# A change to a kernel

A Trainium2 kernel in Tile for eight cores. Each change is traced through the code before it is run; then its result is given, and at the end why.

## The inputs

From the reference program:

~~~python
D_MODEL = 2048
BATCH = 1
SEQ = 256
DEPTH = 2
N_EVEN = (DEPTH + 1) // 2
N_ODD = DEPTH // 2
EPS = 1e-6
A_HEADS = 8
A_QK_DIM = 64
A_V_DIM = 2 * A_QK_DIM
A_QK_WIDTH = A_HEADS * 2 * A_QK_DIM
A_WIDTH = A_HEADS * A_V_DIM
ROPE_THETA = 500000.0
ROPE_DIM = A_QK_DIM // 4
Q_BLOCK = 128
B_GROUPS = 8
B_GROUP_DIM = 128
B_WIDTH = B_GROUPS * B_GROUP_DIM
B_CHUNK = 128
EVEN_IN = 2 * A_QK_WIDTH + A_WIDTH + 2 * B_WIDTH
EVEN_OUT = A_WIDTH + B_WIDTH
C_EXPAND = 128
C_HEADS = D_MODEL // C_EXPAND
C_DK = C_EXPAND
C_DV = D_MODEL // C_HEADS
C_WIDTH = C_HEADS * C_DK
C_CHUNK = 64
ODD_IN = 5 * C_WIDTH
FFN_HIDDEN = ((8 * D_MODEL // 3 + 255) // 256) * 256
kernel_name = "hybrid_diffattn_gmlp_hgrn2_encoder"
_first_inputs = setup_float32
_narrow_inputs = setup_float32
~~~

The reference program's inputs, by name, type and shape, before any split over the cores:

~~~text
x: bfloat16 [1, 256, 2048]
mix_norm: bfloat16 [2, 2048]
even_w_in: bfloat16 [1, 2048, 5120]
even_w_out: bfloat16 [1, 2048, 2048]
diff_lq1: bfloat16 [1, 64]
diff_lk1: bfloat16 [1, 64]
diff_lq2: bfloat16 [1, 64]
diff_lk2: bfloat16 [1, 64]
diff_subln: bfloat16 [1, 128]
gmlp_ln_g: bfloat16 [1, 1024]
gmlp_ln_b: bfloat16 [1, 1024]
gmlp_w_s: bfloat16 [1, 8, 128, 128]
gmlp_b_s: bfloat16 [1, 8, 128]
hgrn_w_in: bfloat16 [1, 2048, 10240]
hgrn_w_out: bfloat16 [1, 2048, 2048]
hgrn_lower_bounds: bfloat16 [2, 2, 2048]
hgrn_g_norm: bfloat16 [1, 2048]
ffn_norm: bfloat16 [2, 2048]
ffn_w_gate: bfloat16 [2, 2048, 5632]
ffn_w_up: bfloat16 [2, 2048, 5632]
ffn_w_down: bfloat16 [2, 5632, 2048]
final_norm: bfloat16 [2048]
~~~

## The kernel

This version passes the check below. Parts that the changes do not touch are left out, as marked.

~~~python
import math
import ml_dtypes
import numpy as np
import concourse.bass as bass
from concourse import mybir
ALL = ("core_a", "core_b", "hbm")
GROUPS = [list(range(8))]
EPS = 1e-6
D = 2048
def input_shard_spec():
    return {
        "even_w_out": (None, None, ALL),
# ... lines 13 to 24 left out
def _constants():
# ... lines 26 to 31 left out
    rope = np.stack([c16, s16]).transpose(2, 0, 1, 3).reshape(128, 64).astype(np.float32)
# ... lines 33 to 38 left out
def kernel(tc, ins, outs):
    nc = tc.nc
    bf, f32, u32 = mybir.dt.bfloat16, mybir.dt.float32, mybir.dt.uint32
    A = mybir.ActivationFunctionType
    O = mybir.AluOpType
    X = mybir.AxisListType.X
# ... lines 45 to 54 left out
    ):
        def bank(shape=(128, 512), dt=f32):
            return pp.tile(list(shape), dt, tag="bank", name="bank", bufs=7)
        def tbank():
            return bank((128, 1024), bf)
        def b4(name, shape, dt):
            return sp.tile(list(shape), dt, name=name, tag="b4", bufs=5)
        def c2(name, shape, dt):
            return sp.tile(list(shape), dt, name=name, tag="c2", bufs=8)
        def c1(name, shape, dt):
            return sp.tile(list(shape), dt, name=name, tag="c1", bufs=13)
        def ra(name, shape):
            return wp.tile(list(shape), bf, name=name, tag="ra", bufs=10)
        def rb(name):
            return wp.tile([128, 16, 256], bf, name=name, tag="rb", bufs=4)
        stream = []
        FREE = 6
        DEPTH = 3
        def wload(dst, src):
            dma = nc.sync.dma_start(out=dst, in_=src)
            if len(stream) >= FREE:
                tc.add_manual_dep(dma.ins, stream[-DEPTH].ins.name, SYNC, reason="pace")
            stream.append(dma)
        x_sb = [b4(f"x_sb{t}", [128, 2048], bf) for t in range(2)]
        for t in range(2):
            for q in range(2):
                wload(x_sb[t][:, q * 1024:(q + 1) * 1024], ins["x"][0, t * 128:(t + 1) * 128, q * 1024:(q + 1) * 1024])
        mk = sp.tile([128, 4, 128], bf, name="mk")
        nc.scalar.dma_start(out=mk[:, 0, :], in_=masks_d[:, 0:128])
        pra = sp.tile([16, 128], bf, name="pra")
# ... lines 85 to 99 stand in the diff
        w_u = ra("w_u", [128, 16, 128])
        for q in range(2):
            w0_sec(w_u[:, q * 8:q * 8 + 8, :], 3, q * 8, 8)
        rope = sp.tile([128, 2, 2, 16], f32, name="rope")
        nc.scalar.dma_start(out=rope[:].rearrange("p a b c -> p (a b c)"), in_=rope_d[:, :])
        NP = 16
        prow = sp.tile([NP, 128], bf, name="prow")
        nc.scalar.dma_start(out=prow[0:4, :], in_=ins["ffn_norm"][:, :].rearrange("l (a b) -> (l a) b", b=128))
        nc.scalar.dma_start(out=prow[4:5, :], in_=ins["gmlp_b_s"][0, :, :])
        nc.scalar.dma_start(out=prow[5:6, :], in_=ins["diff_subln"][0:1, :])
        nc.scalar.dma_start(out=prow[6:8, :], in_=ins["hgrn_g_norm"][0, :].rearrange("(a b) -> a b", b=128))
        nc.scalar.dma_start(out=prow[8:16, :], in_=ins["hgrn_lower_bounds"][:, :, :].rearrange("d l (a b) -> (d l a) b", b=128))
        ws = sp.tile([128, 128], bf, name="ws")
        nc.scalar.dma_start(out=ws[:], in_=ins["gmlp_w_s"][0, 0, :, :])
        prow1 = sp.tile([1, 512], bf, name="prow1")
        nc.scalar.dma_start(out=prow1[:, 0:128], in_=ins["gmlp_ln_g"][0:1, :])
# ... lines 116 to 122 stand in the diff
        xres = sp.tile([128, 2, 256], bf, name="xres")
        nc.sync.dma_start(out=xres[:], in_=ins["x"][0, :, :].rearrange("(t p) d -> p t d", p=128)[:, :, bass.ds(pid * 256, 256)])
        def load_cols(name, key, l=0):
            w = rb(name)
# ... lines 127 to 150 left out
        ident = mk[:, 0, :]
        wbank = pp.tile([128, 512], f32, tag="warm", name="warm", bufs=1)
        onesb = sp.tile([1, 128], bf, name="onesb")
        nc.gpsimd.memset(onesb[:], 1.0)
        def warm(n):
            for _ in range(n):
                nc.tensor.matmul(wbank[:, :], ident, mk[:].rearrange("p a b -> p (a b)"), start=True, stop=True)
# ... lines 158 to 162 left out
        QT, KT = {}, {}
        for B in LV:
            QT[B] = sp.tile([128, 4, 128], bf, name=f"QT{B}")
            KT[B] = sp.tile([128, 4, 128], bf, name=f"KT{B}")
            nc.gpsimd.memset(QT[B][:], 0.0)
            nc.gpsimd.memset(KT[B][:], 0.0)
        def rstd_of(ss, scale, n=1):
            v = sp.tile([128, n], f32, name="rv", tag=f"rv{n}", bufs=4)
            nc.vector.tensor_scalar(out=v[:], in0=ss, scalar1=scale, scalar2=EPS, op0=O.mult, op1=O.add)
            r = sp.tile([128, n], f32, name="rs", tag=f"rs{n}", bufs=6)
            nc.gpsimd.tensor_tensor(out=r[:], in0=v[:], in1=mhalf[:, 0:n], op=O.pow)
            return r
        junk = sp.tile([128, 256], bf, name="junk")
        jbig = b4("jbig", [128, 2048], bf)
        ssx = sp.tile([128, 2], f32, name="ssx")
        pps = tbank()
# ... lines 179 to 181 left out
        xT = [b4(f"xT{q}", [128, 8, 256], bf) for q in range(2)]
        for t in range(2):
            nc.scalar.activation(out=jbig[:], in_=x_sb[t][:], func=A.Square, accum_out=ssx[:, t:t + 1])
            for q in range(2):
                tp = tbank()
                for i in range(8):
                    k = q * 8 + i
                    nc.tensor.transpose(tp[:, i * 128:(i + 1) * 128], x_sb[t][:, k * 128:(k + 1) * 128], ident)
                nc.vector.tensor_tensor(
                    out=xT[q][:, :, t * 128:(t + 1) * 128],
                    in0=tp[:].rearrange("p (a b) -> p a b", b=128),
                    in1=gmx[:, q * 8:(q + 1) * 8].unsqueeze(2).to_broadcast([128, 8, 128]), op=O.mult)
# ... lines 194 to 233 stand in the diff
        nc.vector.tensor_reduce(out=lsum[:], in_=lpr[:].rearrange("p (a b) -> p a b", a=2), axis=X, op=O.add)
        lexp = sp.tile([128, 2], f32, name="lexp")
# ... lines 236 to 329 stand in the diff
                cc.wait_inc(cc.sems[0], inc, acquire=[dst[:]])
        def gtile(t):
            return sp.tile([128, 8, 258], bf, name="gat", tag=f"gat{t}", bufs=2)
        def ptile(t):
            return sp.tile([128, 258], bf, name="pay", tag=f"pay{t}", bufs=2)
        def stat_col(pay):
            return pay[:, 256:258].bitcast(f32)
        def gstat_rstd(g):
            s = sp.tile([128, 1], f32, name="gss", tag="gss", bufs=4)
# ... lines 339 to 363 stand in the diff
            nc.tensor.transpose(tp[:, 0:128], oa[:, t, :], ident)
            nc.tensor.transpose(tp[:, 128:256], ob[:, t, :], ident)
            nc.vector.tensor_scalar(out=pay[:, 0:128], in0=tp[:, 0:128], scalar1=subln8[:], scalar2=None, op0=O.mult)
            nc.scalar.copy(out=pay[:, 128:256], in_=tp[:, 128:256])
            nc.gpsimd.memset(stat_col(pay), 0.0)
            allgather(g, pay, t)
            mg.append(g)
        wo0 = load_cols("wo0", "even_w_out")
        wg0 = [load_gu(0, "ffn_w_gate", g) for g in range(4)]
        wu0 = [load_gu(0, "ffn_w_up", g) for g in range(4)]
        wd0 = [load_d(0, n) for n in range(2)]
        pps = tbank()
        nc.tensor.transpose(pps[:, 0:2], prm[:, :], ident[0:2, 0:2])
        nc.vector.tensor_copy(out=par[:, 16:18], in_=pps[:, 0:2])
        pl = par[:, 8:16].rearrange("p (d l h) -> p d l h", d=2, l=2)
        ldiff = sp.tile([128, 2, 2], f32, name="ldiff")
        nc.vector.tensor_tensor(out=ldiff[:], in0=pl[:, :, 1, :], in1=pl[:, :, 0, :], op=O.subtract)
        lbt = sp.tile([128, 4], f32, name="lbt")
        nc.scalar.activation(out=lbt[:], in_=ldiff[:].rearrange("p d h -> p (d h)"), func=A.Tanh, scale=0.5)
        fs = sp.tile([128, 4], f32, name="fs")
        nfs = sp.tile([128, 4], f32, name="nfs")
        fb = sp.tile([128, 4], f32, name="fb")
        nc.vector.tensor_scalar(out=fs[:], in0=lbt[:], scalar1=-0.25, scalar2=0.25, op0=O.mult, op1=O.add)
# ... lines 387 to 403 stand in the diff
                self.hg, self.sg, self.rs, self.hT = hg, [None, None], [None, None], [None, None]
            def proj(self, t, w):
                bs = [bank(), bank()]
                for k in range(16):
                    for n in range(2):
                        nc.tensor.matmul(bs[n][:, 0:352], self.hg[t][:, k // 2, (k % 2) * 128:(k % 2 + 1) * 128], w[k // 4][:, k % 4, n * 352:(n + 1) * 352], start=(k == 0), stop=(k == 15))
                return bs
            def gate(self, t, w):
                self.rs[t] = gstat_rstd(self.hg[t])
                bs = self.proj(t, w)
                self.sg[t] = sp.tile([128, 704], bf, name="sg", tag="sg", bufs=2)
                for n in range(2):
                    nc.scalar.activation(out=self.sg[t][:, n * 352:(n + 1) * 352], in_=bs[n][:, 0:352], func=A.Silu, scale=self.rs[t][:])
            def up(self, t, w):
                bs = self.proj(t, w)
# ... lines 419 to 427 stand in the diff
                for k in range(2):
                    nc.tensor.transpose(tp[0:96, 512 + k * 128:640 + k * 128], hid[:, 512 + k * 96:608 + k * 96], ident)
# ... lines 430 to 438 stand in the diff
                        nc.tensor.matmul(b[:, :], self.hT[t][0:kp, k * 128:(k + 1) * 128], wd[n][0:kp, k, :], start=(k == 0), stop=(k == 5))
                    dst = snd[:, 2 * n:2 * n + 2, :].rearrange("p a b -> p (a b)")
                    if n % 2:
# ... lines 442 to 450 stand in the diff
            for s in range(8):
                nc.tensor.matmul(b[:, 0:256], ident, rcv[:, s, :], start=(s == 0), stop=(s == 7))
# ... lines 453 to 470 stand in the diff
            for c in range(2):
                for k in range(16):
                    nc.tensor.matmul(b[:, (off + c) * 128:(off + c + 1) * 128], w[:, k, c * 128:(c + 1) * 128],
                                     g[:, k // 2, (k % 2) * 128:(k % 2 + 1) * 128], start=(k == 0), stop=(k == 15))
        def proj_tok(g, w):
            b = bank()
# ... lines 477 to 479 left out
        def rep(a, n):
            return a[:].unsqueeze(1).to_broadcast([128, n, 128])
        vt = sp.tile([128, 2, 256], bf, name="vt")
# ... lines 483 to 485 left out
        def scan_proj(t, g):
            o = Scan()
            o.g, o.t = g, t
            o.bf_ = bank()
# ... lines 490 to 492 left out
        def scan_rstd(o):
            o.r = gstat_rstd(o.g)
            o.dg = c1("dg", [128, 128], f32)
            nc.vector.tensor_scalar(out=o.dg[:], in0=identf[:], scalar1=o.r[:], scalar2=None, op0=O.mult)
        def scan_spread(o):
            b = bank()
# ... lines 499 to 518 stand in the diff
            lf = c2("lf", [128, 4, 128], f32)
            C = sp.tile([128, 4, 130], f32, name="C", tag="C", bufs=2)
            nc.gpsimd.memset(C[:, :, 0:2], 0.0)
            nc.scalar.preload_act_table_set("natural_log_exp_and_others")
            for n in range(4):
                nc.scalar.activation(out=lf[:, n, :], in_=o.sf[:, n, :], func=A.Ln, scale=fs[:, n:n + 1], bias=fb[:, n:n + 1])
                d = n // 2
                nc.vector.tensor_tensor_scan(out=C[:, n, 1 + d:129 + d], data0=lf[:, n, :], data1=lf[:, n, :], initial=0.0, op0=O.add, op1=O.bypass)
                nc.gpsimd.tensor_scalar(out=o.kk[:, n, :], in0=o.sf[:, n, :], scalar1=nfs[:, n:n + 1], scalar2=fs[:, n:n + 1], op0=O.mult, op1=O.add)
            src = C[:, :, 1:129]
            Ds = {}
            for B in LV + [8]:
# ... lines 531 to 537 left out
            if t == 0:
                for n in range(4):
                    e = 128 + n // 2
                    nc.scalar.activation(out=E[:, n, :], in_=C[:, n, 1:129], func=A.Exp, scale=-1.0, bias=C[:, n, e:e + 1])
            else:
                nc.scalar.activation(out=E[:], in_=src, func=A.Exp)
# ... lines 544 to 547 left out
            for B in LV:
                H = B // 2
                El = c1("E", [128, 4, 128], bf)
                Dv = Ds[B][:].rearrange("p g (n b) -> p (g n) b", b=B)
                Ev = El[:].rearrange("p g (n b) -> p (g n) b", b=B)
# ... lines 553 to 559 stand in the diff
                    nc.vector.tensor_tensor(out=o.QX[:], in0=o.qs[:], in1=E[:, 2 * qd:2 * qd + 2, :], op=O.mult)
                    nc.vector.tensor_scalar(out=Ds[8][:], in0=Ds[8][:], scalar1=40.0, scalar2=-40.0, op0=O.min, op1=O.max)
                E4 = El[:].rearrange("p g (n b) -> p g n b", b=B)
                Q4 = QT[B][:].rearrange("p g (n b) -> p g n b", b=B)
                K4 = KT[B][:].rearrange("p g (n b) -> p g n b", b=B)
                q4 = o.qs[:].rearrange("p g (n b) -> p g n b", b=B)
                k4 = o.kk[:].rearrange("p g (n b) -> p g n b", b=B)
                for d in range(2):
                    gsl = slice(2 * d, 2 * d + 2)
                    qsl = slice(H, B) if d == 0 else slice(0, H)
                    ksl = slice(0, H) if d == 0 else slice(H, B)
# ... lines 571 to 582 left out
        def scan_scores(o):
            t = o.t
            b = bank()
            for n in range(4):
                nc.tensor.matmul(b[:, n * 128:(n + 1) * 128], KT[128][:, n, :], QT[128][:, n, :], start=(n == 0), stop=False, skip_group_check=True)
            for B in (64, 32):
                for n in range(4):
                    for a in range(128 // B):
                        bs = slice(a * B, (a + 1) * B)
                        nc.tensor.matmul(b[a * B:(a + 1) * B, n * 128 + a * B:n * 128 + (a + 1) * B], KT[B][:, n, bs], QT[B][:, n, bs], start=False, stop=(B == 32 and n == 3 and a == 3), skip_group_check=True)
            o.S = sp.tile([128, 4, 128], bf, name="S128", tag="S128", bufs=2)
            nc.scalar.copy(out=o.S[:].rearrange("p a b -> p (a b)"), in_=b[:])
            b = bank()
            for n in range(4):
                nc.tensor.matmul(b[:, n * 128:(n + 1) * 128], KT[16][:, n, :], QT[16][:, n, :], start=True, stop=True)
            o.S16 = sp.tile([128, 4, 128], bf, name="S16", tag="S16", bufs=2)
            nc.vector.tensor_tensor(out=o.S16[:], in0=b[:].rearrange("p (a b) -> p a b", a=4), in1=mk[:, 1, :].unsqueeze(1).to_broadcast([128, 4, 128]), op=O.mult)
            b = bank()
            for n in range(4):
                nc.tensor.matmul(b[:, n * 128:(n + 1) * 128], o.K8[:, n, :], o.Q8[:, n, :], start=True, stop=True)
            o.S8 = sp.tile([128, 4, 128], bf, name="S8", tag="S8", bufs=2)
            nc.vector.tensor_tensor(out=o.S8[:].rearrange("p (d h) b -> p d h b", d=2), in0=b[:].rearrange("p (d h b) -> p d h b", d=2, h=2),
                                    in1=mk[:, 2:4, :].unsqueeze(2).to_broadcast([128, 2, 2, 128]), op=O.mult)
        oA = scan_proj(0, hgA)
# ... lines 607 to 618 stand in the diff
        wo1 = load_cols("wo1", "hgrn_w_out")
# ... lines 620 to 642 stand in the diff
        for t, o in enumerate((oA, oB)):
            b = bank()
            for hh in range(2):
                ops = [(S_[:, 2 * d + hh, :], vt[:, t, hh * 128:(hh + 1) * 128]) for S_ in (o.S, o.S16, o.S8) for d in range(2)]
                dx = 0 if t == 1 else 1
                ops.append((SX[:, 2 * dx + hh, :], vt[:, 1 - t, hh * 128:(hh + 1) * 128]))
                for i, (l, r) in enumerate(ops):
                    nc.tensor.matmul(b[:, hh * 128:(hh + 1) * 128], l, r, start=(i == 0), stop=(i == len(ops) - 1))
            pay, g = ptile(t), gtile(t)
            og = c1("og", [128, 256], bf)
            nc.vector.tensor_tensor(out=og[:], in0=b[:, 0:256], in1=sgl[:, t, :], op=O.mult)
            nc.scalar.activation(out=junk[:], in_=b[:, 0:256], func=A.Square, accum_out=stat_col(pay))
            tp = tbank()
            for j in range(2):
                nc.tensor.transpose(tp[:, j * 128:(j + 1) * 128], og[:, j * 128:(j + 1) * 128], ident)
            nc.vector.tensor_scalar(out=pay[:, 0:128], in0=tp[:, 0:128], scalar1=par[:, 6:7], scalar2=None, op0=O.mult)
            nc.scalar.mul(out=pay[:, 128:256], in_=tp[:, 128:256], mul=par[:, 7:8])
# ... lines 660 to 675 stand in the diff
            jk = c1("jk", [128, 256], bf)
            nc.scalar.activation(out=jk[:], in_=h[:, t, :], func=A.Square, accum_out=stat_col(pay))
            allgather(g, pay, t)
            return g
        def finish_out(t, g):
            r = gstat_rstd(g)
            for q in range(2):
                ot = c2("ot", [128, 4, 256], bf)
                nc.vector.tensor_scalar(out=ot[:], in0=g[:, 4 * q:4 * q + 4, 0:256], scalar1=r[:], scalar2=None, op0=O.mult)
                eng = nc.scalar if q else nc.sync
# ... lines 686 to 702 stand in the diff
~~~

## The check

Each version is built for the chip and then run in the instruction-level simulator with its race detector on. The run must end, and the outputs must be finite and agree with the reference within bounds. A version can fail by a data race, a semaphore race, a deadlock, NaN or inf, wrong values, a read of memory that it has not written, or a refusal by the build. The simulator fills memory that was never written with NaN and refuses most reads of bytes that still belong to an earlier tile. Tile gives a tile its slot at its first write; tiles of one tag take their slots in the order in which the code first writes them, while other ready work may be reordered; a deadlock over slots is found when the kernel is built.

## Change 1, to the kernel above

~~~diff
--- before.py
+++ after.py
@@ -85,15 +85,15 @@
         nc.scalar.dma_start(out=pra[:], in_=ins["mix_norm"][0, :].rearrange("(a b) -> a b", b=128))
         def w0_sec(dst, s, k0, nk):
             wload(dst, ins["even_w_in"][0, k0 * 128:(k0 + nk) * 128, s * 1024:(s + 1) * 1024].rearrange("(k p) c -> p k c", p=128)[:, :, bass.ds(pid * 128, 128)])
-        w_vb = ra("w_vb", [128, 16, 128])
-        for q in range(2):
-            w0_sec(w_vb[:, q * 8:q * 8 + 8, :], 4, q * 8, 8)
         w_qk = []
         for q in range(2):
             w = ra("w_qk", [128, 8, 2, 128])
             w0_sec(w[:, :, 0, :], 0, q * 8, 8)
             w0_sec(w[:, :, 1, :], 1, q * 8, 8)
             w_qk.append(w)
+        w_vb = ra("w_vb", [128, 16, 128])
+        for q in range(2):
+            w0_sec(w_vb[:, q * 8:q * 8 + 8, :], 4, q * 8, 8)
         w_v = ra("w_v", [128, 16, 128])
         for q in range(2):
             w0_sec(w_v[:, q * 8:q * 8 + 8, :], 2, q * 8, 8)
@@ -116,7 +116,7 @@
         nc.scalar.dma_start(out=prow1[:, 128:256], in_=ins["gmlp_ln_b"][0:1, :])
         for n, key in enumerate(("diff_lq1", "diff_lq2", "diff_lk1", "diff_lk2")):
             nc.scalar.dma_start(out=prow1[:, 256 + n * 64:320 + n * 64], in_=ins[key][0:1, :])
-        nc.scalar.preload_act_table_set("gelu_apprx_tanh_and_others")
+        nc.scalar.preload_act_table_set("exp_and_others")
         prm = sp.tile([2, 128], bf, name="prm")
         nc.sync.dma_start(out=prm[:], in_=ins["mix_norm"][1, :].rearrange("(r a b) -> r a b", a=2, b=128)[bass.ds(pid, 1), :, :].rearrange("r a b -> (r a) b"))
         nc.sync.dma_start(out=mk[:, 1:4, :].rearrange("p a b -> p (a b)"), in_=masks_d[:, 128:512])
@@ -194,40 +194,92 @@
         rx = rstd_of(ssx[:], 1.0 / D, 2)
         def xs(k, t):
             return xT[k // 8][:, k % 8, t * 128:(t + 1) * 128]
-        def even_proj(rhs, n):
-            bs = [bank(), bank()]
-            for k in range(16):
+        def even_proj(bs, rhs, n, ks=range(16)):
+            for k in ks:
                 for t in range(2):
                     nc.tensor.matmul(bs[t][:, 0:n], xs(k, t), rhs(k), start=(k == 0), stop=(k == 15))
-            return bs
+        rxh = sp.tile([128, 2], f32, name="rxh")
+        nc.vector.tensor_scalar_mul(out=rxh[:], in0=rx[:], scalar1=0.5)
+        G1, G2 = 4 * 0.044715, 2 * 0.7978845608028654
+        def gelu_a(name, bs):
+            zh = c1("zh" + name, [128, 2, 128], f32)
+            sq = c1("sq" + name, [128, 2, 128], f32)
+            for t in range(2):
+                nc.scalar.mul(out=zh[:, t, :], in_=bs[t][:, 0:128], mul=rxh[:, t:t + 1])
+            nc.scalar.activation(out=sq[:], in_=zh[:], func=A.Square)
+            return zh, sq
+        def gelu_b(zh, sq):
+            nc.vector.tensor_scalar(out=sq[:], in0=sq[:], scalar1=G1, scalar2=1.0, op0=O.mult, op1=O.add)
+            nc.vector.tensor_tensor(out=sq[:], in0=sq[:], in1=zh[:], op=O.mult)
+        def gelu_c(zh, sq):
+            nc.scalar.activation(out=sq[:], in_=sq[:], func=A.Tanh, scale=G2)
+        def gelu_d(dst, zh, sq):
+            f2 = lambda a: a.rearrange("p t c -> p (t c)")
+            nc.vector.scalar_tensor_tensor(out=f2(dst[:]), in0=f2(sq[:]), scalar=1.0, in1=f2(zh[:]), op0=O.add, op1=O.mult)
+        pqk = [bank(), bank()]
+        even_proj(pqk, lambda k: w_qk[k // 8][:, k % 8, :, :].rearrange("p s c -> p (s c)"), 256)
+        qk = c1("qk", [128, 2, 256], bf)
+        nc.vector.tensor_scalar(out=qk[:, 0, :], in0=pqk[0][:, 0:256], scalar1=rx[:, 0:1], scalar2=None, op0=O.mult)
+        nc.scalar.mul(out=qk[:, 1, :], in_=pqk[1][:, 0:256], mul=rx[:, 1:2])
+        qk16 = qk[:].rearrange("p t (g d) -> p (t g) d", d=64)
+        ra_ = sp.tile([128, 8, 16], f32, name="ra_")
+        rb_ = sp.tile([128, 8, 16], f32, name="rb_")
+        v4 = lambda a: a.rearrange("p (t g) d -> p t g d", t=2)
+        rp = lambda n, a, b: rope[:, n, :, a:b].unsqueeze(2).to_broadcast([128, 2, 4, b - a])
+        nc.vector.tensor_tensor(out=v4(ra_[:]), in0=v4(qk16[:, :, 0:16]), in1=rp(0, 0, 16), op=O.mult)
+        nc.vector.tensor_tensor(out=v4(rb_[:, :, 0:8]), in0=v4(qk16[:, :, 8:16]), in1=rp(1, 0, 8), op=O.mult)
+        nc.vector.tensor_tensor(out=v4(rb_[:, :, 8:16]), in0=v4(qk16[:, :, 0:8]), in1=rp(1, 8, 16), op=O.mult)
+        nc.vector.tensor_tensor(out=qk16[:, :, 0:16], in0=ra_[:], in1=rb_[:], op=O.add)
+        pvb = [bank(), bank()]
+        even_proj(pvb, lambda k: w_vb[:, k, :], 128, range(8))
+        tq = tbank()
+        for n in range(2):
+            for t in range(2):
+                nc.tensor.transpose(tq[:, n * 256 + t * 128:n * 256 + (t + 1) * 128], qk[:, t, n * 128:(n + 1) * 128], ident)
+        qkT = c1("qkT", [128, 2, 256], bf)
+        nc.vector.tensor_copy(out=qkT[:, 0, :], in_=tq[:, 0:256])
+        nc.scalar.copy(out=qkT[:, 1, :], in_=tq[:, 256:512])
+        even_proj(pvb, lambda k: w_vb[:, k, :], 128, range(8, 16))
+        zvb, svb_ = gelu_a("vb", pvb)
+        sc = [bank(), bank()]
+        mx = sp.tile([128, 4], f32, name="mx")
+        nmx = sp.tile([128, 4], f32, name="nmx")
+        pr = c2("pr", [128, 4, 256], bf)
+        sm = sp.tile([128, 4], f32, name="sm")
+        for t in range(2):
+            for c in range(2):
+                nc.tensor.matmul(sc[t][:, c * 256:(c + 1) * 256], qkT[c * 64:(c + 1) * 64, 0, t * 128:(t + 1) * 128], qkT[c * 64:(c + 1) * 64, 1, :], start=True, stop=True)
+        for t in range(2):
+            ts_ = slice(2 * t, 2 * t + 2)
+            nc.vector.tensor_reduce(out=mx[:, ts_], in_=sc[t][:].rearrange("p (c k) -> p c k", c=2), axis=X, op=O.max)
+            nc.vector.tensor_scalar_mul(out=nmx[:, ts_], in0=mx[:, ts_], scalar1=-0.125)
+        for t in range(2):
+            for c in range(2):
+                n = 2 * t + c
+                nc.scalar.activation(out=pr[:, n, :], in_=sc[t][:, c * 256:(c + 1) * 256], func=A.Exp, scale=0.125, bias=nmx[:, n:n + 1], accum_out=sm[:, n:n + 1])
+            if t == 0:
+                gelu_b(zvb, svb_)
+                gelu_c(zvb, svb_)
+        par = sp.tile([128, 18], f32, name="par")
+        pps = tbank()
+        nc.tensor.transpose(pps[:, 0:NP], prow[:, :], ident[0:NP, 0:NP])
+        wst_ps = tbank()
+        nc.tensor.transpose(wst_ps[:, 0:128], ws[:], ident)
+        bp = bank()
+        nc.tensor.matmul(bp[:, :], onesb[:, :], prow1[:, :], start=True, stop=True)
         vbg = c1("vbg", [128, 2, 128], f32)
         stat = sp.tile([128, 4], f32, name="stat")
-        bvb = even_proj(lambda k: w_vb[:, k, :], 128)
-        for t in range(2):
-            nc.scalar.activation(out=vbg[:, t, :], in_=bvb[t][:, 0:128], func=A.Gelu_apprx_tanh, scale=rx[:, t:t + 1], accum_out=stat[:, 2 * t:2 * t + 1])
-        for t in range(2):
-            nc.scalar.activation(out=junk[:, 0:128], in_=vbg[:, t, :], func=A.Square, accum_out=stat[:, 2 * t + 1:2 * t + 2])
+        gelu_d(vbg, zvb, svb_)
+        nc.vector.tensor_reduce(out=stat[:, 0:2], in_=vbg[:], axis=X, op=O.add)
+        for t in range(2):
+            nc.scalar.activation(out=junk[:, 0:128], in_=vbg[:, t, :], func=A.Square, accum_out=stat[:, 2 + t:3 + t])
         gstat = sp.tile([128, 8, 4], f32, name="gstat")
         with tc.collective(replica_groups=GROUPS, shared_outs=[gstat[:]], sems=1) as cc:
             inc = cc.remote_dma_broadcast_einops(gstat[:], stat[:], remote_sem=cc.sems[0], repeat="R p f -> S p R f")
             cc.wait_inc(cc.sems[0], inc, acquire=[gstat[:]])
-        par = sp.tile([128, 18], f32, name="par")
-        pps = tbank()
-        nc.tensor.transpose(pps[:, 0:NP], prow[:, :], ident[0:NP, 0:NP])
-        nc.vector.tensor_copy(out=par[:, 0:NP], in_=pps[:, 0:NP])
-        wst_ps = tbank()
-        nc.tensor.transpose(wst_ps[:, 0:128], ws[:], ident)
-        wst = sp.tile([128, 128], bf, name="wst")
-        nc.vector.tensor_copy(out=wst[:], in_=wst_ps[:, 0:128])
-        identf = sp.tile([128, 128], f32, name="identf")
-        nc.vector.tensor_copy(out=identf[:], in_=ident)
-        subln8 = sp.tile([128, 1], f32, name="subln8")
-        nc.vector.tensor_scalar_mul(out=subln8[:], in0=par[:, 5:6], scalar1=0.8)
-        lam = sp.tile([128, 1], f32, name="lam")
-        bp = bank()
-        nc.tensor.matmul(bp[:, :], onesb[:, :], prow1[:, :], start=True, stop=True)
         bpar = c2("bpar", [128, 512], f32)
         nc.vector.tensor_copy(out=bpar[:], in_=bp[:, :])
+        lam = sp.tile([128, 1], f32, name="lam")
         lpr = sp.tile([128, 128], f32, name="lpr")
         nc.vector.tensor_tensor(out=lpr[:], in0=bpar[:, 256:384], in1=bpar[:, 384:512], op=O.mult)
         lsum = sp.tile([128, 2], f32, name="lsum")
@@ -236,94 +288,73 @@
         nc.scalar.activation(out=lexp[:], in_=lsum[:], func=A.Exp)
         lam_init = 0.8 - 0.6 * math.exp(-0.3 * 0)
         nc.vector.tensor_scalar(out=lam[:], in0=lexp[:, 0:1], scalar1=lexp[:, 1:2], scalar2=lam_init, op0=O.subtract, op1=O.add)
-        pqk = even_proj(lambda k: w_qk[k // 8][:, k % 8, :, :].rearrange("p s c -> p (s c)"), 256)
-        qk = c1("qk", [128, 2, 256], bf)
-        nc.vector.tensor_scalar(out=qk[:, 0, :], in0=pqk[0][:, 0:256], scalar1=rx[:, 0:1], scalar2=None, op0=O.mult)
-        nc.scalar.mul(out=qk[:, 1, :], in_=pqk[1][:, 0:256], mul=rx[:, 1:2])
-        qk16 = qk[:].rearrange("p t (g d) -> p (t g) d", d=64)
-        ra_ = sp.tile([128, 8, 16], f32, name="ra_")
-        rb_ = sp.tile([128, 8, 16], f32, name="rb_")
-        nc.vector.tensor_tensor(out=ra_[:].rearrange("p (t g) d -> p t g d", t=2), in0=qk16[:, :, 0:16].rearrange("p (t g) d -> p t g d", t=2), in1=rope[:, 0].unsqueeze(2).to_broadcast([128, 2, 4, 16]), op=O.mult)
-        nc.vector.tensor_tensor(out=rb_[:, :, 0:8].rearrange("p (t g) d -> p t g d", t=2), in0=qk16[:, :, 8:16].rearrange("p (t g) d -> p t g d", t=2), in1=rope[:, 1, :, 0:8].unsqueeze(2).to_broadcast([128, 2, 4, 8]), op=O.mult)
-        nc.vector.tensor_tensor(out=rb_[:, :, 8:16].rearrange("p (t g) d -> p t g d", t=2), in0=qk16[:, :, 0:8].rearrange("p (t g) d -> p t g d", t=2), in1=rope[:, 1, :, 8:16].unsqueeze(2).to_broadcast([128, 2, 4, 8]), op=O.mult)
-        nc.vector.tensor_tensor(out=qk16[:, :, 0:16], in0=ra_[:], in1=rb_[:], op=O.add)
-        tq = tbank()
-        for n in range(2):
-            for t in range(2):
-                nc.tensor.transpose(tq[:, n * 256 + t * 128:n * 256 + (t + 1) * 128], qk[:, t, n * 128:(n + 1) * 128], ident)
-        qkT = c1("qkT", [128, 2, 256], bf)
-        nc.vector.tensor_copy(out=qkT[:, 0, :], in_=tq[:, 0:256])
-        nc.scalar.copy(out=qkT[:, 1, :], in_=tq[:, 256:512])
-        sc = [bank(), bank()]
-        mx = sp.tile([128, 4], f32, name="mx")
-        nmx = sp.tile([128, 4], f32, name="nmx")
-        pr = c2("pr", [128, 4, 256], bf)
-        sm = sp.tile([128, 4], f32, name="sm")
-        for c in range(2):
-            for t in range(2):
-                nc.tensor.matmul(sc[c][:, t * 256:(t + 1) * 256], qkT[c * 64:(c + 1) * 64, 0, t * 128:(t + 1) * 128], qkT[c * 64:(c + 1) * 64, 1, :], start=True, stop=True)
-        for c in range(2):
-            nc.vector.tensor_reduce(out=mx[:, 2 * c:2 * c + 2], in_=sc[c][:].rearrange("p (t k) -> p t k", t=2), axis=X, op=O.max)
-            nc.vector.tensor_scalar_mul(out=nmx[:, 2 * c:2 * c + 2], in0=mx[:, 2 * c:2 * c + 2], scalar1=-0.125)
-        for c in range(2):
-            for t in range(2):
-                n = 2 * c + t
-                nc.scalar.activation(out=pr[:, n, :], in_=sc[c][:, t * 256:(t + 1) * 256], func=A.Exp, scale=0.125, bias=nmx[:, n:n + 1], accum_out=sm[:, n:n + 1])
         v = c1("v", [128, 2, 128], bf)
-        pv = even_proj(lambda k: w_v[:, k, :], 128)
+        pv = [bank(), bank()]
+        even_proj(pv, lambda k: w_v[:, k, :], 128)
         for t in range(2):
             nc.scalar.mul(out=v[:, t, :], in_=pv[t][:, 0:128], mul=rx[:, t:t + 1])
-        u = c1("u", [128, 2, 128], bf)
-        pu = even_proj(lambda k: w_u[:, k, :], 128)
-        for t in range(2):
-            nc.scalar.activation(out=u[:, t, :], in_=pu[t][:, 0:128], func=A.Gelu_apprx_tanh, scale=rx[:, t:t + 1])
+        ri = sp.tile([128, 4], f32, name="ri")
+        rl = sp.tile([128, 2], f32, name="rl")
+        att = c1("att", [128, 2, 256], bf)
+        oa = sp.tile([128, 2, 128], bf, name="oa")
+        sso = sp.tile([128, 2], f32, name="sso")
+        aT = c1("aT", [128, 2, 2, 128], bf)
+        def diff(t):
+            nc.vector.reciprocal(out=ri[:, 2 * t:2 * t + 2], in_=sm[:, 2 * t:2 * t + 2])
+            nc.vector.tensor_scalar(out=rl[:, t:t + 1], in0=ri[:, 2 * t + 1:2 * t + 2], scalar1=lam[:], scalar2=None, op0=O.mult)
+            p1 = c1("p1", [128, 256], f32)
+            nc.vector.tensor_scalar(out=p1[:], in0=pr[:, 2 * t + 1, :], scalar1=rl[:, t:t + 1], scalar2=None, op0=O.mult)
+            nc.vector.scalar_tensor_tensor(out=att[:, t, :], in0=pr[:, 2 * t, :], scalar=ri[:, 2 * t:2 * t + 1], in1=p1[:], op0=O.mult, op1=O.subtract)
+        def diff_turn(t):
+            ta = tbank()
+            for j in range(2):
+                nc.tensor.transpose(ta[:, j * 128:(j + 1) * 128], att[:, t, j * 128:(j + 1) * 128], ident)
+            nc.scalar.copy(out=aT[:, t].rearrange("p a b -> p (a b)"), in_=ta[:, 0:256])
+        def diff_av(t):
+            op = bank()
+            for j in range(2):
+                nc.tensor.matmul(op[:, 0:128], aT[:, t, j, :], v[:, j, :], start=(j == 0), stop=(j == 1))
+            nc.scalar.activation(out=junk[:, 128:256], in_=op[:, 0:128], func=A.Square, accum_out=sso[:, t:t + 1])
+            return op
+        diff(0)
+        diff(1)
+        nc.vector.tensor_copy(out=par[:, 0:NP], in_=pps[:, 0:NP])
+        wst = sp.tile([128, 128], bf, name="wst")
+        nc.vector.tensor_copy(out=wst[:], in_=wst_ps[:, 0:128])
+        subln8 = sp.tile([128, 1], f32, name="subln8")
+        nc.vector.tensor_scalar_mul(out=subln8[:], in0=par[:, 5:6], scalar1=0.8)
+        diff_turn(0)
+        pu = [bank(), bank()]
+        even_proj(pu, lambda k: w_u[:, k, :], 128, range(8))
+        op0 = diff_av(0)
+        diff_turn(1)
+        even_proj(pu, lambda k: w_u[:, k, :], 128, range(8, 16))
+        op1 = diff_av(1)
+        zu, su_ = gelu_a("u", pu)
         gs = sp.tile([128, 4], f32, name="gs")
         nc.vector.tensor_reduce(out=gs[:], in_=gstat[:].rearrange("p r f -> p f r"), axis=X, op=O.add)
         mu = sp.tile([128, 4], f32, name="mu")
         nc.vector.tensor_scalar_mul(out=mu[:], in0=gs[:], scalar1=1.0 / 1024)
         var = sp.tile([128, 2], f32, name="var")
         vbn = c1("vbn", [128, 2, 128], bf)
-        for t in range(2):
-            m = mu[:, 2 * t:2 * t + 1]
-            nc.vector.tensor_scalar(out=var[:, t:t + 1], in0=m, scalar1=m, scalar2=None, op0=O.mult)
-            nc.vector.tensor_tensor(out=var[:, t:t + 1], in0=mu[:, 2 * t + 1:2 * t + 2], in1=var[:, t:t + 1], op=O.subtract)
+        nc.vector.tensor_tensor(out=var[:], in0=mu[:, 0:2], in1=mu[:, 0:2], op=O.mult)
+        nc.vector.tensor_tensor(out=var[:], in0=mu[:, 2:4], in1=var[:], op=O.subtract)
         rv = rstd_of(var[:], 1.0, 2)
-        ri = sp.tile([128, 4], f32, name="ri")
-        nc.vector.reciprocal(out=ri[:], in_=sm[:])
-        rl = sp.tile([128, 2], f32, name="rl")
-        nc.vector.tensor_scalar(out=rl[:], in0=ri[:, 2:4], scalar1=lam[:], scalar2=None, op0=O.mult)
-        att = c1("att", [128, 2, 256], bf)
-        oa = sp.tile([128, 2, 128], bf, name="oa")
-        sso = sp.tile([128, 2], f32, name="sso")
-        aT = c1("aT", [128, 2, 2, 128], bf)
-        for t in range(2):
-            p1 = c1("p1", [128, 256], f32)
-            nc.vector.tensor_scalar(out=p1[:], in0=pr[:, 2 + t, :], scalar1=rl[:, t:t + 1], scalar2=None, op0=O.mult)
-            nc.vector.scalar_tensor_tensor(out=att[:, t, :], in0=pr[:, t, :], scalar=ri[:, t:t + 1], in1=p1[:], op0=O.mult, op1=O.subtract)
-        for t in range(2):
-            ta = tbank()
-            for j in range(2):
-                nc.tensor.transpose(ta[:, j * 128:(j + 1) * 128], att[:, t, j * 128:(j + 1) * 128], ident)
-            nc.scalar.copy(out=aT[:, t].rearrange("p a b -> p (a b)"), in_=ta[:, 0:256])
+        ro0 = rstd_of(sso[:, 0:1], 1.0 / 128)
+        ro1 = rstd_of(sso[:, 1:2], 1.0 / 128)
         for t in range(2):
             tmp = sp.tile([128, 128], f32, name="vtmp", tag="vtmp", bufs=2)
-            nc.vector.tensor_scalar(out=tmp[:], in0=vbg[:, t, :], scalar1=mu[:, 2 * t:2 * t + 1], scalar2=rv[:, t:t + 1], op0=O.subtract, op1=O.mult)
+            nc.vector.tensor_scalar(out=tmp[:], in0=vbg[:, t, :], scalar1=mu[:, t:t + 1], scalar2=rv[:, t:t + 1], op0=O.subtract, op1=O.mult)
             nc.vector.tensor_tensor(out=tmp[:], in0=tmp[:], in1=bpar[:, 0:128], op=O.mult)
             nc.vector.tensor_tensor(out=vbn[:, t, :], in0=tmp[:], in1=bpar[:, 128:256], op=O.add)
-        ops_ = []
-        for t in range(2):
-            op = bank()
-            for j in range(2):
-                nc.tensor.matmul(op[:, 0:128], aT[:, t, j, :], v[:, j, :], start=(j == 0), stop=(j == 1))
-            nc.scalar.activation(out=junk[:, 128:256], in_=op[:, 0:128], func=A.Square, accum_out=sso[:, t:t + 1])
-            ops_.append(op)
-        ro = rstd_of(sso[:], 1.0 / 128, 2)
         svp = bank()
         nc.tensor.matmul(svp[:, 0:256], wst[:], vbn[:].rearrange("p t c -> p (t c)"), start=True, stop=True)
-        svb = c1("svb", [128, 2, 128], f32)
-        nc.vector.tensor_scalar(out=svb[:].rearrange("p t c -> p (t c)"), in0=svp[:, 0:256], scalar1=par[:, 4:5], scalar2=None, op0=O.add)
-        for t in range(2):
-            nc.vector.tensor_scalar(out=oa[:, t, :], in0=ops_[t][:, 0:128], scalar1=ro[:, t:t + 1], scalar2=None, op0=O.mult)
+        for t, (op, ro) in enumerate(((op0, ro0), (op1, ro1))):
+            nc.vector.tensor_scalar(out=oa[:, t, :], in0=op[:, 0:128], scalar1=ro[:], scalar2=None, op0=O.mult)
+        gelu_b(zu, su_)
+        gelu_c(zu, su_)
+        u = c1("u", [128, 2, 128], f32)
+        gelu_d(u, zu, su_)
         def allgather(dst, src, t):
             with tc.collective(replica_groups=GROUPS, shared_outs=[dst[:]], sems=1, stream=("ag", t)) as cc:
                 inc = cc.remote_dma_broadcast_einops(dst[:].bitcast(u32), src[:].bitcast(u32), remote_sem=cc.sems[0], repeat="R p f -> S p R f")
@@ -339,25 +370,28 @@
             nc.vector.tensor_reduce(out=s[:], in_=g[:, :, 256:258].bitcast(f32).rearrange("p r o -> p o r"), axis=X, op=O.add)
             return rstd_of(s[:], 1.0 / D)
         h = sp.tile([128, 2, 256], f32, name="h")
-        def send_h(t, acc, res, gcol, scale=None):
-            pay, g = ptile(t), gtile(t)
+        identf = sp.tile([128, 128], f32, name="identf")
+        nc.gpsimd.tensor_copy(out=identf[:], in_=ident)
+        def new_h(t, acc, res, scale=None):
             hb = c1("hb", [128, 256], bf)
             sc_ = 1.0 if scale is None else scale[:]
             nc.vector.scalar_tensor_tensor(out=hb[:], in0=acc[:, 0:256], scalar=sc_, in1=res, op0=O.mult, op1=O.add)
             nc.vector.scalar_tensor_tensor(out=h[:, t, :], in0=acc[:, 0:256], scalar=sc_, in1=res, op0=O.mult, op1=O.add)
+            return hb
+        def send_h(t, hb, gcol):
+            pay, g = ptile(t), gtile(t)
             tp = tbank()
             for j in range(2):
                 nc.tensor.transpose(tp[:, j * 128:(j + 1) * 128], hb[:, j * 128:(j + 1) * 128], ident)
             jk = c1("jk", [128, 256], bf)
+            nc.scalar.activation(out=jk[:], in_=h[:, t, :], func=A.Square, accum_out=stat_col(pay))
             nc.vector.tensor_scalar(out=pay[:, 0:128], in0=tp[:, 0:128], scalar1=par[:, gcol:gcol + 1], scalar2=None, op0=O.mult)
             nc.scalar.mul(out=pay[:, 128:256], in_=tp[:, 128:256], mul=par[:, gcol + 1:gcol + 2])
-            nc.scalar.activation(out=jk[:], in_=h[:, t, :], func=A.Square, accum_out=stat_col(pay))
             allgather(g, pay, t)
             return g
         ob = sp.tile([128, 2, 128], bf, name="ob")
         mg = []
-        for t in range(2):
-            nc.vector.tensor_tensor(out=ob[:, t, :], in0=svb[:, t, :], in1=u[:, t, :], op=O.mult)
+        nc.vector.scalar_tensor_tensor(out=ob[:].rearrange("p t c -> p (t c)"), in0=svp[:, 0:256], scalar=par[:, 4:5], in1=u[:].rearrange("p t c -> p (t c)"), op0=O.add, op1=O.mult)
         for t in range(2):
             pay, g = ptile(t), gtile(t)
             tp = tbank()
@@ -387,17 +421,28 @@
         nc.vector.tensor_scalar_mul(out=nfs[:], in0=fs[:], scalar1=-1.0)
         nc.vector.tensor_scalar(out=fb[:], in0=lbt[:], scalar1=0.25, scalar2=0.75, op0=O.mult, op1=O.add)
         nc.scalar.preload_act_table_set("silu_and_others")
-        def out_proj(t, g, w, evn):
-            hp = bank()
-            for k in range(16):
+        def out_proj(hp, g, w, evn, ks):
+            for k in ks:
                 r, j = k // 2, k % 2
                 nc.tensor.matmul(hp[:, 0:256], g[:, r, j * 128:(j + 1) * 128], w[:, j * 8 + r if evn else k, :], start=(k == 0), stop=(k == 15))
-            return hp
+        def out_projs(mg, w, evn, res, gcol):
+            hp = [bank(), bank()]
+            ro = [None, None]
+            if not evn:
+                ro[0] = gstat_rstd(mg[0])
+            out_proj(hp[0], mg[0], w, evn, range(16))
+            hb0 = new_h(0, hp[0], res[:, 0, :], ro[0])
+            if not evn:
+                ro[1] = gstat_rstd(mg[1])
+            out_proj(hp[1], mg[1], w, evn, range(6))
+            g0 = send_h(0, hb0, gcol)
+            out_proj(hp[1], mg[1], w, evn, range(6, 16))
+            hb1 = new_h(1, hp[1], res[:, 1, :], ro[1])
+            warm(2)
+            g1 = send_h(1, hb1, gcol)
+            return [g0, g1]
         warm(6)
-        hg = []
-        for t in range(2):
-            hp = out_proj(t, mg[t], wo0, True)
-            hg.append(send_h(t, hp, xres[:, t, :], 0))
+        hg = out_projs(mg, wo0, True, xres, 0)
         warm(4)
         class Ffn:
             def __init__(self, hg):
@@ -419,9 +464,8 @@
                 hid = sp.tile([128, 704], bf, name="hid", tag="hid", bufs=2)
                 for n in range(2):
                     nc.vector.scalar_tensor_tensor(out=hid[:, n * 352:(n + 1) * 352], in0=bs[n][:, 0:352], scalar=self.rs[t][:], in1=self.sg[t][:, n * 352:(n + 1) * 352], op0=O.mult, op1=O.mult)
-                self.hid = hid
-            def turn(self, t):
-                hid = self.hid
+                return hid
+            def turn(self, t, hid):
                 tp = tbank()
                 for k in range(4):
                     nc.tensor.transpose(tp[:, k * 128:(k + 1) * 128], hid[:, k * 128:(k + 1) * 128], ident)
@@ -430,9 +474,11 @@
                 self.hT[t] = sp.tile([128, 768], bf, name="hT", tag="hT", bufs=2)
                 nc.vector.tensor_copy(out=self.hT[t][:, 0:512], in_=tp[:, 0:512])
                 nc.scalar.copy(out=self.hT[t][0:96, 512:768], in_=tp[0:96, 512:768])
-            def down(self, t, wd, tag):
-                snd, rcv = b4("snd", [128, 8, 256], bf), b4("rcv", [128, 8, 256], bf)
-                for n in range(4):
+            def down(self, t, wd, ns):
+                if 0 in ns:
+                    self.snd, self.rcv = b4("snd", [128, 8, 256], bf), b4("rcv", [128, 8, 256], bf)
+                snd, rcv = self.snd, self.rcv
+                for n in ns:
                     b = bank()
                     for k in range(6):
                         kp = 128 if k < 4 else 96
@@ -442,9 +488,10 @@
                         nc.vector.tensor_copy(out=dst, in_=b[:, :])
                     else:
                         nc.scalar.copy(out=dst, in_=b[:, :])
-                with tc.collective(replica_groups=GROUPS, shared_outs=[rcv[:]], sems=1, stream=("aa", t)) as cc:
-                    inc = cc.remote_dma_broadcast_einops(rcv[:], snd[:], remote_sem=cc.sems[0], rearrange="R p S f -> S p R f")
-                    cc.wait_inc(cc.sems[0], inc, acquire=[rcv[:]])
+                if 3 in ns:
+                    with tc.collective(replica_groups=GROUPS, shared_outs=[rcv[:]], sems=1, stream=("aa", t)) as cc:
+                        inc = cc.remote_dma_broadcast_einops(rcv[:], snd[:], remote_sem=cc.sems[0], rearrange="R p S f -> S p R f")
+                        cc.wait_inc(cc.sems[0], inc, acquire=[rcv[:]])
                 return rcv
         def fold(rcv):
             b = bank()
@@ -453,18 +500,21 @@
             return b
         f = Ffn(hg)
         f.gate(0, wg0)
+        hid0 = f.up(0, wu0)
         f.gate(1, wg0)
         wd0 += [load_d(0, n) for n in (2, 3)]
         wf = [load_sec(1), load_sec(2)]
         wq = load_sec(0)
         wi = load_sec(3)
-        f.up(0, wu0)
-        f.turn(0)
-        rcA = f.down(0, wd0, 0)
-        f.up(1, wu0)
-        hgA = send_h(0, fold(rcA), h[:, 0, :], 16)
-        f.turn(1)
-        rcB = f.down(1, wd0, 0)
+        f.turn(0, hid0)
+        rcA = f.down(0, wd0, range(4))
+        hid1 = f.up(1, wu0)
+        fa = fold(rcA)
+        f.turn(1, hid1)
+        hbA = new_h(0, fa, h[:, 0, :])
+        f.down(1, wd0, [0])
+        hgA = send_h(0, hbA, 16)
+        rcB = f.down(1, wd0, [1, 2, 3])
         wg1 = [load_gu(1, "ffn_w_gate", g) for g in range(4)]
         wu1 = [load_gu(1, "ffn_w_up", g) for g in range(4)]
         def projT(g, b, off, w):
@@ -499,20 +549,26 @@
             nc.tensor.matmul(b[:, 0:128], onesf[:], o.dg[:], start=True, stop=True)
             o.rbc = sp.tile([128, 128], f32, name="rbc", tag="rbc", bufs=2)
             nc.vector.tensor_copy(out=o.rbc[:], in_=b[:, 0:128])
-        def scan_gates(o):
-            t = o.t
+        def scan_gates_a(o):
             zf = c2("zf", [128, 4, 128], f32)
             nc.vector.tensor_tensor(out=zf[:], in0=o.bf_[:].rearrange("p (a b) -> p a b", a=4), in1=rep(o.rbc, 4), op=O.mult)
+            return zf
+        def scan_gates_b(o, zf):
             o.sf = c2("sf", [128, 4, 128], f32)
             nc.scalar.activation(out=o.sf[:], in_=zf[:], func=A.Tanh, scale=0.5)
-        def scan_q(o):
-            t = o.t
+        def scan_gates(o):
+            scan_gates_b(o, scan_gates_a(o))
+        def scan_q_a(o):
             b = bank()
             projT(o.g, b, 0, wq)
             zq = c1("zq", [128, 2, 128], f32)
             nc.vector.tensor_tensor(out=zq[:], in0=b[:, 0:256].rearrange("p (a b) -> p a b", a=2), in1=rep(o.rbc, 2), op=O.mult)
+            return zq
+        def scan_q_b(o, zq):
             o.qs = sp.tile([128, 2, 128], bf, name="qs", tag="qs", bufs=2)
             nc.scalar.activation(out=o.qs[:], in_=zq[:], func=A.Silu)
+        def scan_q(o):
+            scan_q_b(o, scan_q_a(o))
         def scan_levels(o):
             t = o.t
             o.kk = sp.tile([128, 4, 128], bf, name="kk", tag="kk", bufs=2)
@@ -553,7 +609,7 @@
                 nc.scalar.activation(out=Ev[:, :, 0:H], in_=Dv[:, :, 0:H], func=A.Exp, scale=-1.0)
                 nc.scalar.activation(out=Ev[:, :, H:B], in_=Dv[:, :, H:B], func=A.Exp)
                 Es[B] = El
-                if B == 16:
+                if B == 32:
                     yield
                 if B == 128:
                     nc.vector.tensor_tensor(out=o.KX[:], in0=o.kk[:, 2 * kd:2 * kd + 2, :], in1=E[:, 2 * kd:2 * kd + 2, :], op=O.mult)
@@ -607,12 +663,14 @@
         scan_rstd(oA)
         scan_spread(oA)
         scan_gates(oA)
-        hgB = send_h(1, fold(rcB), h[:, 1, :], 16)
+        fbk = fold(rcB)
         scan_q(oA)
+        hbB = new_h(1, fbk, h[:, 1, :])
+        hgB = send_h(1, hbB, 16)
         bi = proj_tok(hgA, wi)
-        nc.vector.tensor_scalar(out=vt[:, 0, :], in0=bi[:, 0:256], scalar1=oA.r[:], scalar2=None, op0=O.mult)
         la = scan_levels(oA)
         next(la)
+        nc.vector.tensor_scalar(out=vt[:, 0, :], in0=bi[:, 0:256], scalar1=oA.r[:], scalar2=None, op0=O.mult)
         oB = scan_proj(1, hgB)
         scan_rstd(oB)
         wgs = load_sec(4)
@@ -620,23 +678,28 @@
         wd1 = [load_d(1, n) for n in range(2)]
         next(la)
         scan_spread(oB)
+        zfB = scan_gates_a(oB)
+        zqB = scan_q_a(oB)
         for _ in la:
             pass
-        scan_gates(oB)
-        scan_q(oB)
+        nc.scalar.preload_act_table_set("silu_and_others")
+        scan_gates_b(oB, zfB)
+        scan_q_b(oB, zqB)
+        lb_ = scan_levels(oB)
+        next(lb_)
         bi = proj_tok(hgB, wi)
         nc.vector.tensor_scalar(out=vt[:, 1, :], in0=bi[:, 0:256], scalar1=oB.r[:], scalar2=None, op0=O.mult)
         scan_scores(oA)
         bg = [proj_tok(hgA, wgs), proj_tok(hgB, wgs)]
-        for _ in scan_levels(oB):
+        for _ in lb_:
             pass
-        scan_scores(oB)
         b = bank()
         for n in range(4):
             k_, q_ = (oA.KX, oB.QX) if n < 2 else (oB.KX, oA.QX)
             nc.tensor.matmul(b[:, n * 128:(n + 1) * 128], k_[:, n % 2, :], q_[:, n % 2, :], start=True, stop=True)
         SX = c1("SX", [128, 4, 128], bf)
-        nc.vector.tensor_copy(out=SX[:].rearrange("p a b -> p (a b)"), in_=b[:])
+        nc.scalar.copy(out=SX[:].rearrange("p a b -> p (a b)"), in_=b[:])
+        scan_scores(oB)
         for t in range(2):
             nc.scalar.activation(out=sgl[:, t, :], in_=bg[t][:, 0:256], func=A.Silu, scale=(oA, oB)[t].r[:])
         mg = []
@@ -660,16 +723,11 @@
             allgather(g, pay, t)
             mg.append(g)
         warm(6)
-        hg = []
-        for t in range(2):
-            ro = gstat_rstd(mg[t])
-            hp = out_proj(t, mg[t], wo1, False)
-            hg.append(send_h(t, hp, h[:, t, :], 2, scale=ro))
+        hg = out_projs(mg, wo1, False, h, 2)
         warm(4)
         fnb = sp.tile([128, 256], bf, name="fnb")
         nc.sync.dma_start(out=fnb[:], in_=ins["final_norm"][:].rearrange("(o d) -> o d", o=1)[:, bass.ds(pid * 256, 256)].to_broadcast([128, 256]))
-        def finish_send(t, rcv):
-            b = fold(rcv)
+        def finish_send(t, b):
             pay, g = ptile(t), gtile(t)
             nc.vector.tensor_tensor(out=h[:, t, :], in0=b[:, 0:256], in1=h[:, t, :], op=O.add)
             nc.vector.tensor_tensor(out=pay[:, 0:256], in0=h[:, t, :], in1=fnb[:], op=O.mult)
@@ -686,17 +744,18 @@
                 eng.dma_start(out=out[0, t * 128:(t + 1) * 128, q * 1024:(q + 1) * 1024], in_=ot[:].rearrange("p a b -> p (a b)"))
         f = Ffn(hg)
         f.gate(0, wg1)
+        hid0 = f.up(0, wu1)
         f.gate(1, wg1)
         wd1 += [load_d(1, n) for n in (2, 3)]
-        f.up(0, wu1)
-        f.turn(0)
-        rcA = f.down(0, wd1, 1)
-        f.up(1, wu1)
-        gA = finish_send(0, rcA)
-        f.turn(1)
-        rcB = f.down(1, wd1, 1)
+        f.turn(0, hid0)
+        rcA = f.down(0, wd1, range(4))
+        hid1 = f.up(1, wu1)
+        fa = fold(rcA)
+        f.turn(1, hid1)
+        gA = finish_send(0, fa)
+        rcB = f.down(1, wd1, range(4))
         finish_out(0, gA)
         warm(6)
-        gB = finish_send(1, rcB)
+        gB = finish_send(1, fold(rcB))
         finish_out(1, gB)
         order.__exit__(None, None, None)
~~~

### Trace

1. The hunks, in order:
   - Weights: `w_qk` is loaded before `w_vb` (tag `ra`). The ACT preload becomes `exp_and_others`.
   - `even_proj` takes its banks and a `ks` range. Gelu is built from Square and Tanh in `zh`/`sq` (`c1`). q/k/rope/scores move ahead of the `vb` statistics. `sc` is indexed by `t`, and `pr`, `mx`, `sm` are re-indexed. `pps`, `wst_ps`, `bp` are written early and copied later. `stat` columns are re-laid.
   - Attention is split into `diff`, `diff_turn`, `diff_av`. `pu` runs in two halves, `svb` is gone, and `u` becomes f32.
   - `identf` moves to GpSimd. `send_h` splits into `new_h` and `send_h`; `ob` becomes one instruction.
   - `out_projs`: `hp[1]` is accumulated in pieces.
   - FFN: `up` returns `hid`, `down` takes `ns`, and folds move.
   - Scan: gates and q are split, the yield moves to `B == 32`, and B's generator starts before `scan_scores(oA)`.
   - Final FFN: the same regrouping.

2. Weights. Five `ra` tiles are written before the FFN loads, as before: two `w_qk`, `w_vb`, `w_v`, `w_u`. There are eight section loads before and after, and the first consumer is now `pqk`, matching the new order. `w0_sec(w_vb[...], 4, q*8, 8)` still names section 4. This closes.

3. Gelu algebra. `zh = ps * rx/2`, so z = 2·zh. The tanh argument is c(z + a z³) = 2c·zh·(1 + 4a·zh²), with `G1 = 4 * 0.044715` and `G2 = 2 * 0.79788...`. The final line gives (tanh+1)·zh. `rxh` is written by VectorE from `rx` before any `gelu_a`. A `[128,2,128]` f32 tile is 1024 bytes, the size of the existing `zq`, also `c1`. The Trainium skill puts tanh, with exp, in the `exp_and_others` set (ScalarE: Activation LUTs). Values agree.

4. Statistics. `tensor_reduce` over `vbg` fills `stat[:, 0:2]` and the Squares fill columns 2 and 3, so all four are written before the broadcast. The readers use `mu[:, 0:2]` as means and `mu[:, 2:4]` as second moments; `vtmp` subtracts `mu[:, t:t + 1]`. Writers and readers agree.

5. Scores. The old form kept one bank per component: `sc[c][:, t*256:(t+1)*256]`. The new lines are `nc.tensor.matmul(sc[t][:, c * 256:(c + 1) * 256], qkT[c * 64:(c + 1) * 64, 0, ...], qkT[c * 64:(c + 1) * 64, 1, :], start=True, stop=True)`, with `c` inner.
   - t=0, c=0: stationary and moving on partitions 0–63, output columns 0–255 of `sc[0]`, all 128 output partitions.
   - t=0, c=1: operands on partitions 64–127, output columns 256–511 of `sc[0]`.
   - t=1: the same pair into `sc[1]`.

   Each `sc[t]` is 512 f32, that is 2048 bytes, one bank.

   Question: does anything order the c=0 and c=1 writes? K is 64 in both, so the row tiles are rows 0–63 and rows 64–127, disjoint halves of the array. The PSUM page of the Trainium skill says that different row tiles cannot access one PSUM bank at the same time, that software must synchronise them, and that two such TensorE writes into one bank × quadrant raise the collision. Both matmuls write all four quadrants of the same bank. Disjoint columns do not help, because the collision is by bank × quadrant.

   Would Tile insert a wait? Tile gives two TensorE instructions queue order only, and that is not enough across row tiles; a PSUM tile of its own for each row tile separates them. No semaphore or dependency stands between the c=0 and c=1 matmuls, and no other engine's instruction lies between them. The TensorE page allows matmuls in different row groups to run concurrently, starting about 4 ns apart, while each streams 256 columns. In-order start and end do not prevent the overlap. So both write bank `sc[0]` together, and again `sc[1]`.

   `start=True` on the second matmul clears only has_written bits of the bank, not the c=0 data, and nothing accumulates later. The values would be sound if the pair were serial; the fault is the concurrent bank access.

   In the old order, c=0,t=0 and c=0,t=1 shared one row tile and one bank, and c=1 had the other bank, so row tiles never met in a bank. The swap removes that separation.

6. Softmax indices. `n = 2 * t + c`; `diff(t)` uses `pr[:, 2t]` with `ri[2t]` and `pr[:, 2t+1]` with `rl[t]`, where `rl[t] = ri[2t+1]·lam`. The arithmetic is consistent.

7. Bank slots, seven. `pqk` 2, `pvb` 2 and `tq` 1 give five at most; `sc` 2 follows as `pqk` is drained. `pps`, `wst_ps`, `bp` add three, and `sc` is released by Exp. At `pv`, `pps`, `wst_ps`, `bp` and `pv` make five. Their VectorE copies precede `diff_turn(0)` and need no later bank. Afterwards `pu` 2, `op0`, `op1`, one `ta` or `svp` stay within six. No slot cycle.

8. `par`. `pps` is not reassigned before `par[:, 0:NP]` is copied; `subln8` and `par[:, 4:5]` are read after. `ob` has one PSUM tensor input (`svp`) and one SBUF (`u`), legal on VectorE. `identf` is copied by GpSimd from SBUF `mk`, also legal, and `scan_rstd` reads it much later.

9. FFN. `down(1, wd0, [0])` creates `snd`/`rcv`; `[1, 2, 3]` reuses them and sends only when 3 is in `ns`, so all eight blocks are filled: n writes 2n and 2n+1. Two `snd` and two `rcv` fit five `b4` slots. `hid` has two slots for two tiles. `new_h` writes `hb` before overwriting `h`, so an in-place residual is read correctly.

10. Scan. `next(lb_)` runs before `scan_scores(oA)` reads the shared `QT`/`KT`. It is harmless only if the first yield precedes the `for B in LV` writes. The earlier yield lies in lines left out, so no finding rests on it. `zfB` and `zqB` have their own `c2`/`c1` slots, and `rbc` and `qs` have two slots each.

11. Ranking. The one established fault is step 5: matmuls from row tiles 0–63 and 64–127 into one bank with no wait between, in straight-line code, on every core and both values of `t`. It precedes the scan in execution. The expected first report is a PSUM bank conflict between these TensorE writes. The remaining doubt is whether the detector models row-tile concurrency.

Verdict before the run: it fails with a data race (chance of passing: 21 in 100).

### Result

The version failed with a data race.

~~~text
concourse.bass_interp.WorkerRaceCondition: Worker process crashed during simulation: 1 (exit code 1), 2 (exit code 1), 3 (exit code 1), 4 (exit code 1), 6 (exit code 1), 7 (exit code 1), 8 (exit code 1)
Worker 1 raised bass_rust.PsumBankConflict: PSUM bank conflict (core 0): PE WRITE(bank_325) and the earlier PE WRITE(bank_325) both use PSUM bank 2, partitions 0-31, and nothing orders them: the earlier instruction is PE instruction #204 and engine PE is only synchronized with PE instructions through #170. PSUM collision: two Tensor Engine matmuls from different row tiles (stationary operands at SBUF partitions 0 and 64, tiling mode 64x128) write the same PSUM bank quadrant (partitions 0-127 and 0-127) without ordering. The PE array runs different row tiles of one tiling mode concurrently; on  [cut]
Prior Instruction I-331 :  PE Matmult wait:S[Activation_88]>=4 out=[dt.float32@bank_325_set:[[512, 128], [1, 256]]] in=[dt.bfloat16@qkT_301_set+256:[[512, 64], [1, 256]], dt.bfloat16@qkT_301_set:[[512, 64], [1, 128]]] start_tensor_calc=True stop_tensor_calc=True tile_size=(64, 128) tile_position=(0, 0) ldweights=False  layer=timed_kernel
Current Instruction I-332 :  PE Matmult out=[dt.float32@bank_325_set+256:[[512, 128], [1, 256]]] in=[dt.bfloat16@qkT_301_set+33024:[[512, 64], [1, 256]], dt.bfloat16@qkT_301_set+32768:[[512, 64], [1, 128]]] start_tensor_calc=True stop_tensor_calc=True tile_size=(64, 128) tile_position=(64, 0) ldweights=False  update:S[PE_88]+=2 layer=timed_kernel
Prior Instruction Traceback:
File "kernel.py", line 251, in kernel
nc.tensor.matmul(sc[t][:, c * 256:(c + 1) * 256], qkT[c * 64:(c + 1) * 64, 0, t * 128:(t + 1) * 128], qkT[c * 64:(c + 1) * 64, 1, :], start=True, stop=True)
~~~

## Trying a fix

Step 5 found this: I-331 at `tile_position=(0, 0)` and I-332 at `(64, 0)` both write `bank_325`, which is `sc[0]`, at offsets 0 and 256. The repair gives each component `c` its own bank while `pr`, `mx` and `sm` keep `n = 2 * t + c`.

~~~diff
--- before.py
+++ after.py
@@ -249,13 +249,14 @@
         for t in range(2):
             for c in range(2):
-                nc.tensor.matmul(sc[t][:, c * 256:(c + 1) * 256], qkT[c * 64:(c + 1) * 64, 0, t * 128:(t + 1) * 128], qkT[c * 64:(c + 1) * 64, 1, :], start=True, stop=True)
+                nc.tensor.matmul(sc[c][:, t * 256:(t + 1) * 256], qkT[c * 64:(c + 1) * 64, 0, t * 128:(t + 1) * 128], qkT[c * 64:(c + 1) * 64, 1, :], start=True, stop=True)
         for t in range(2):
             ts_ = slice(2 * t, 2 * t + 2)
-            nc.vector.tensor_reduce(out=mx[:, ts_], in_=sc[t][:].rearrange("p (c k) -> p c k", c=2), axis=X, op=O.max)
+            for c in range(2):
+                nc.vector.tensor_reduce(out=mx[:, 2 * t + c:2 * t + c + 1], in_=sc[c][:, t * 256:(t + 1) * 256], axis=X, op=O.max)
             nc.vector.tensor_scalar_mul(out=nmx[:, ts_], in0=mx[:, ts_], scalar1=-0.125)
         for t in range(2):
             for c in range(2):
                 n = 2 * t + c
-                nc.scalar.activation(out=pr[:, n, :], in_=sc[t][:, c * 256:(c + 1) * 256], func=A.Exp, scale=0.125, bias=nmx[:, n:n + 1], accum_out=sm[:, n:n + 1])
+                nc.scalar.activation(out=pr[:, n, :], in_=sc[c][:, t * 256:(t + 1) * 256], func=A.Exp, scale=0.125, bias=nmx[:, n:n + 1], accum_out=sm[:, n:n + 1])
             if t == 0:
                 gelu_b(zvb, svb_)
~~~

Rows 0–63 now write only `sc[0]` and rows 64–127 only `sc[1]`, so the two row tiles never meet in a bank. All four columns of `mx` are still written before `nmx` reads them, and the count of banks is unchanged. `sc[0]` is released after the third Exp instead of the second. The main risk is a fault later in the change that this stop hid, such as the shared `QT`/`KT` around `next(lb_)`; passing is still the likelier outcome. Chance of passing: 77 in 100.

The patched version passed the check.

The pass bears out the cause and clears the later code, `next(lb_)` included, in the simulator; the patched version was not run on a chip. It cures the fault: `c=0` and `c=1` may still overlap. Given up are one bank per `t`, so the `t=0` reads share banks with the `t=1` writes, and one `tensor_reduce` per `t`, now two. The printed code has no other pair of matmuls from different row tiles into one bank.

## Why change 1 failed

The deciding rule comes from the Trainium skill's PSUM page: different row tiles may not access one bank at once, and software must order them. Before the change, `sc[c][:, t * 256:(t + 1) * 256]` gave each row tile its own bank. The fault is real on a chip: that page reports measured error 1004 for such writes at 4 or more fp32 columns per matmul; these have 256.

The trace in hindsight. Step 5 decided it and holds. Its second pair, in `sc[1]`, has the same form, though the message reports only the first.

False, step 2: "There are eight section loads before and after". The `w0_sec` calls are four for `w_qk`, two for `w_vb`, two for `w_v` and two for `w_u`, which is ten in both versions; nothing in the verdict rests on it.

The result settles step 11's doubt: the detector does model row-tile concurrency. Step 10 left the shared `QT`/`KT` question on omitted lines; the failing run stopped before them, and the patched version, which leaves those lines alone, passed.

To carry over. When a change re-indexes matmuls whose operands lie on different row tiles, as at SBUF partitions 0 and 64 here, check that two row tiles of one tiling mode never write the same quadrant of one PSUM bank without a wait or an explicit drain between them; disjoint columns and queue order do not separate them.
